# A change to a kernel

A Trainium2 kernel in raw Bass. Each change is traced through the code before it is run; then its result is given, and at the end why.

## The inputs

From the reference program:

~~~python
D_MODEL = 2048
BATCH = 1
SEQ = 256
DEPTH = 1
NSA_HEADS = 8
NSA_KV_HEADS = 2
NSA_GROUP = NSA_HEADS // NSA_KV_HEADS
HEAD_DIM = 128
NSA_DIM = NSA_HEADS * HEAD_DIM
NSA_KV_DIM = NSA_KV_HEADS * HEAD_DIM
CMP_BLOCK = 32
CMP_STRIDE = 16
SEL_BLOCK = 64
SEL_TOPK = 16
WINDOW = 512
WIN_Q_BLOCK = 128
SEL_Q_BLOCK = 64
ROPE_THETA = 10000.0
FORCE_SCORE = 1e9
DN_HEADS = 8
DN_HEAD_DIM = 128
DN_DIM = DN_HEADS * DN_HEAD_DIM
DN_CHUNK = 64
CONV_K = 4
D_FF = -(-(8 * D_MODEL) // (3 * 256)) * 256
NORM_EPS = 1e-6
NEG_INF = -1e30
IN_SPLITS = (NSA_DIM, 6 * NSA_KV_DIM, 3 * NSA_HEADS, 3 * DN_DIM, DN_DIM, DN_HEADS, DN_HEADS, 2 * D_MODEL)
N_IN = sum(IN_SPLITS)
D_MIX = D_MODEL
RWKV_HEAD = 64
RWKV_WIDTH = D_MIX // 2
RWKV_HEADS = RWKV_WIDTH // RWKV_HEAD
DECAY_LORA = 64
AAA_LORA = 64
GATE_LORA = 160
GN_EPS = 64e-5
QK_NOPE = 128
QK_ROPE = 64
V_HEAD = 128
MLA_WIDTH = D_MIX - RWKV_WIDTH
MLA_HEADS = MLA_WIDTH // V_HEAD
Q_LORA = 512
KV_LORA = 512
Q_BLOCK = 128
CONV_W = 3
def setup_inputs(seed=0):
    out = dict(first_inputs(seed))
    for name, value in second_inputs(seed + 1).items():
        if name != "x":
            out[name + "_2"] = value
    return out
def setup_inputs(seed=0):
    import zlib
    import numpy as np
    out = dict(_drawn_inputs(seed))
    spreads = {}
    factors = {'norm1_w': 3.36,
     'dn_norm_w': 6.308,
     'cmp_pe_k': 8.0,
     'cmp_pe_v': 8.0,
     'norm2_w': 3.164,
     'rwkv_w2_2': 30.72,
     'rwkv_k_k_2': 13.705,
     'rwkv_gn_w_2': 10.665,
     'rwkv_gn_b_2': 29.752,
     'mla_q_norm_g_2': 8.0,
     'mla_kv_norm_g_2': 5.349,
     'ffn_conv_b_2': 18.685,
     'rwkv_k_a_2': 2.95,
     'ffn_norm_g_2': 4.994}
    for name, (base, spread) in spreads.items():
        noise = np.random.default_rng([zlib.crc32(name.encode()), seed]).standard_normal(out[name].shape)
        drawn = base * np.exp(spread * noise) if base else spread * noise
        out[name] = jnp.asarray(drawn.astype(out[name].dtype))
    for name, factor in factors.items():
        out[name] = (out[name] * factor).astype(out[name].dtype)
    return out
~~~

## The kernel

This version passes the check below. Parts that the changes do not touch are left out, as marked.

~~~python
import itertools
from contextlib import ExitStack
import numpy as np
import concourse.bass as bass
from concourse import mybir
F32 = mybir.dt.float32
F32R = mybir.dt.float32r
I32 = mybir.dt.int32
ALU = mybir.AluOpType
ACT = mybir.ActivationFunctionType
AX = mybir.AxisListType
MUL, ADD, SUB, MAX = ALU.mult, ALU.add, ALU.subtract, ALU.max
# ... lines 13 to 26 left out
STREAMS = 2
OUT = [[0, 1, 2, 3], [8, 9, 10, 11, 12, 13, 14, 15, 4, 5, 6, 7]]
FIRST = [(0, 2), (2, 2), (4, 4), (8, 4), (12, 4)]
LAG = {"PE": 0.23, "DVE": 0.12, "ACT": 0.14, "POOL": 0.12}
LOAD = 1.28
TILE, SLIM, TILE4, TILE33, ROWS = 0.346, 0.341, 0.432, 0.23, 0.70
HIGHS, LOWS, COPY, JOIN, SCALE = 0.96, 1.145, 0.3, 0.34, 0.8
INVERSE = [("blk", ("DVE", 2.17), ("PE", 0.25)), ("inv0", ("DVE", 3.75))] \
    + [(f"inv{lev}{x}", ("PE", 0.5), ("DVE", {"3a": 0.45, "3b": 0.7, "4b": 1.1, "5b": 0.95}.get(f"{lev}{x}", 0.28)))
       for lev in range(3, 7) for x in "ab"]
GATES = [("tr", ("PE", 0.57), ("ACT", 0.25)), ("act", ("ACT", 0.26, "exp"), ("DVE", 1.1)), ("exp", ("ACT", 1.83)), ("sp", ("DVE", 1.6)),
         ("cs", ("PE", 0.42), ("ACT", 0.15), ("DVE", 0.1)), ("kdf", ("ACT", 0.15, "exp"))]
DELTA = [("tanh", ("ACT", 1.4, "exp")), ("silu", ("DVE", 1.8)), ("sq", ("ACT", 0.96)), ("ss", ("PE", 1.75), ("ACT", 1.05, "sqrt")),
         ("rec0", ("DVE", 3.27)), ("rec1", ("DVE", 3.27)), ("nrm", ("DVE", 2.8)), ("gb", ("PE", 0.87), ("ACT", 0.52, "exp"), ("DVE", 1.2)),
         ("ge", ("ACT", 2.35, "exp")), ("kk", ("PE", 1.75), ("DVE", 1.63)), ("lt", ("PE", 0.45), ("+POOL", 2.2), ("ACT", 0.5)),
         ("vk", ("PE", 0.67), ("ACT", 0.5), ("DVE", 0.95))] + INVERSE \
# ... lines 43 to 49 stand in the diff
    + [("G0", ("PE", 0.44), ("ACT", 0.2)), ("sa0", ("PE", 0.44), ("ACT", 0.24)), ("o0", ("PE", 1.32), ("ACT", 0.18), ("DVE", 0.27)),
       ("G1", ("PE", 0.66), ("ACT", 0.2)), ("sa1", ("PE", 0.44), ("ACT", 0.24)), ("o1", ("PE", 1.08), ("ACT", 0.2)),
       ("mean", ("PE", 0.43), ("ACT", 0.32)), ("var", ("PE", 0.43), ("ACT", 0.37, "sqrt")), ("fin", ("DVE", 2.12), ("+POOL", 2.6))]
ROPE1 = (("DVE", 2.9),)
ROPE = (("PE", 0.87), ("DVE", 1.95))
def turn(nk, products, last):
    small = nk < 128
    out = [("s", ("PE", 0.86 * products), ("DVE", 0.6))] * (nk // 256)
    dve = 0.75 if small else 0.5 + 0.0105 * nk
    out.append(("s", ("PE", 0.86 * products), ("DVE", dve)))
    out += [("sm1", ("ACT", 0.2 if small else 0.1 + 0.0034 * nk, "exp")), ("sm2", ("DVE", 0.75 if small else 0.5 + 0.0094 * nk))]
    out += [("t", ("PE", 0.44), ("ACT", 0.5))] * (nk // 256) + [("t", ("PE", 0.44), ("ACT", 0.5))]
    return out + ([("o", ("PE", last), ("ACT", 0.52))] if last else [])
def layout():
    at, out = 0, {}
    for name, n in [
# ... lines 66 to 71 left out
        ("w2k", 128), ("w2v", 128), ("mu", 27), ("w0", 8), ("a0", 8), ("k_k", 8), ("k_a", 8), ("r_k", 8),
# ... lines 73 to 87 left out
        self.sem, self.known, self.n, self.at = sem, known, 0, {}
    def inc(self, *name):
        self.n += 1
        if name:
            assert name not in self.at, name
            self.at[name] = self.n
        return 1
    def after(self, *name):
        return 1 if self.known is None else self.known[name]
# ... lines 97 to 104 left out
    def take(self, *dims):
        size = 1
        for d in dims:
            size *= d
        a = self.ap[:, self.at:self.at + size]
        self.at += size
        assert self.at <= self.n, (self.at, self.n)
        return a if len(dims) == 1 else shaped(a, *dims)
class Unit:
    def __init__(self, kind, key, name, kt, bank):
        self.kind, self.key, self.name, self.kt, self.bank = kind, key, name, kt, bank
# ... lines 116 to 274 left out
    def take(self, c=None, *name):
        b = self.banks[self.n % len(self.banks)]
        self.n += 1
        before = self.freed.get(b)
        self.freed[b] = (c, name)
        return b, before
# ... lines 281 to 300 left out
def arrange(main, sides):
# ... lines 302 to 313 left out
        for n, (_, _, needs) in enumerate(steps):
# ... lines 315 to 317 left out
    after_ = [(place, 0.0) for place, *_ in main["PE"]] + [(1e9, 0.0)]
    for i in reversed(range(len(main["PE"]))):
        after_[i] = main["PE"][i][0], after_[i + 1][1] + main["PE"][i][1]
# ... lines 321 to 367 left out
    while left:
# ... lines 369 to 371 left out
        here = main["PE"][at["PE"]][0] if at["PE"] < len(main["PE"]) else 1e8
        for e in engines:
            can = []
            if at[e] < len(main[e]):
                place, _, needs, _, *_ = main[e][at[e]]
                t = when(needs, e)
                if t < 1e9:
                    can.append((max(free[e], t), e != "PE" and here >= place + 1.25, 0, 0, t, None))
# ... lines 380 to 388 left out
        assert best is not None, [(e, main[e][at[e]]) for e in engines if at[e] < len(main[e])]
# ... lines 390 to 403 left out
        name, parts, _ = sides[s][n]
# ... lines 405 to 420 left out
def build(nc, known=None):
# ... lines 422 to 433 left out
    for _, _, kt, cl in blocks:
# ... lines 435 to 437 left out
    with ctx:
# ... lines 439 to 474 left out
        ps = [ctx.enter_context(nc.psum_tensor(f"ps{i}", [128, 512], F32)) for i in range(8)]
# ... lines 476 to 505 left out
        def C(name, a=0, b=None):
            at, n = cols[name]
            return cst[:, at + a:at + (n if b is None else b)]
# ... lines 509 to 567 left out
        lw = [lw0, lw12[:, 0:1024], lw12[:, 1024:2048]]
        cos_at = u_at + ar.at
        cos2, sin2 = ar.take(SEQ), ar.take(SEQ)
        lh = ar.take(4, SEQ)
# ... lines 572 to 578 left out
        for _ in range(STREAMS):
            w = {}
            w["raw"] = [ar.take(3, 257) for _ in range(2)]
            a0 = ar.at
# ... lines 583 to 695 left out
        before = {}
# ... lines 697 to 699 left out
        for m, (name, _, kt, cl) in enumerate(blocks):
# ... lines 701 to 715 left out
        for m in range(M + 3):
# ... lines 717 to 730 left out
            work["ACT"].append((m - 0.5, COPY * (len(own) + later.count("mg") + later.count("up")), [("end", u.i) for u in own] + [("data", u.i) for u in p.ends.get(m - 2, []) if u.kind == "mg"],
                                [("free" if one_half(u) else "half", u.i) for u in own] + [("data", u.i) for u in own if one_half(u) and u not in scaled], "exp" if mixed else None))
            work["DVE"].append((m - 0.5, sum(JOIN if u.kind == "wout" or slim(u) else 2 * JOIN + 0.1 if sums_x(u) or u.kind == "up" else JOIN for u in then) + JOIN * later.count("up"),
                                [("end" if sums_x(u) else "half", u.i) for u in then], [("free", u.i) for u in then]))
            work["POOL"].append((m - 0.5, SCALE * len(scaled), [("free", u.i) for u in scaled], [("data", u.i) for u in scaled]))
            work["POOL"].append((m, 0.0, [("used", m - 1)] if 0 < m <= M else [], []))
# ... lines 737 to 743 left out
            work["DVE"].append((m, LOWS * n + hold, [("hi", x)], [("lo", x), ("parts", m)]))
# ... lines 745 to 772 left out
        def raw_of(q):
            return ws[q % STREAMS]["raw"][q // STREAMS % 2]
# ... lines 775 to 809 left out
        def _(e):
            def mm(out, l, r, start, stop):
                return e.matmul(out, l, r, start=start, stop=stop)
# ... lines 813 to 963 left out
            def invert(pc, vc_, take, X, XT, LT, Y, tag):
# ... lines 965 to 968 left out
                mm(ps[b][:, 0:196], C("B8"), rows_.rearrange("p i k -> p (i k)"), True, True).then_inc(pc.sem, pc.inc("blk", tag))
                yield "blk"
                for lev in range(3, 7):
# ... lines 972 to 981 left out
                    i.then_inc(pc.sem, pc.inc("ia", lev, tag))
# ... lines 983 to 992 left out
                    i.then_inc(pc.sem, pc.inc("ib", lev, tag))
                    yield f"inv{lev}b"
            def turns(rota):
                def take(c, *name):
                    b, before = rota.take(c, *name)
                    if before is not None:
                        e.wait_ge(before[0].sem, before[0].after(*before[1]))
                    return b
                return take
            def deltanet():
                take = turns(Rota([5, 6, 7]))
                for g in range(4):
# ... lines 1005 to 1024 left out
                    i.then_inc(dpe.sem, dpe.inc("kk", g))
# ... lines 1026 to 1029 left out
                    yield "kk"
# ... lines 1031 to 1143 left out
                            for h in range(4):
                                p_ = PT[m][:, h, :] if m else PT[0][0:16, h, :]
                                t = mm(ps[b][:, 128 * h:128 * h + 128], v, p_, m == 0 and h == 0, m == len(pt) - 1 and h == 3)
                        t.then_inc(npe.sem, npe.inc("o", n))
                        yield "o"
            def rwkv(s):
                w = ws[s]
                pc, ac, vc_, qc = rpe[s], ract[s], rdve[s], rpool[s]
                take = turns(Rota([3 + 2 * s, 4 + 2 * s]))
                AR, Bt, Kt = w["AR"], w["B"], w["K"]
                P1, P2, Vp, SAp, G, Br, Kr, S = [w[n] for n in ("P1", "P2", "Vp", "SAp", "G", "Br", "Kr", "S")]
                X, XT, Y = w["X"], w["XT"], w["Y"]
                E, F, yc = w["E"], w["rk"], w["X"].rearrange("p a b -> p (a b)")[:, 0:256]
                sq = w["X"].rearrange("p a b -> p (a b)")[:, 256:512]
# ... lines 1158 to 1172 stand in the diff
                    mm(ps[b][:, 0:256], bones, E, True, True).then_inc(pc.sem, pc.inc("kk", q))
                    yield "kk"
                    b = take(vc_, "bon", q)
                    e.wait_ge(qc.sem, qc.after("rk", q))
                    mm(ps[b][:, 0:256], bones, F, True, True).then_inc(pc.sem, pc.inc("rk", q))
                    yield "rk"
                    b = take(ac, "kr", q)
                    e.wait_ge(vc_.sem, vc_.after("ab", q))
                    tr(ps[b][:, 0:128], v[:, 0:128])
                    tr(ps[b][:, 128:256], v[:, 128:256])
                    mm(ps[b][:, 256:384], Bt[:, 0:128], ident, True, True)
                    mm(ps[b][:, 384:512], Kt[:, 0:128], ident, True, True).then_inc(pc.sem, pc.inc("rows", q))
                    yield "rows"
                    for x, src in ((1, Bt), (2, Kt)):
                        bs = [take(vc_, "p", x, h, q) for h in range(2)]
                        for c in range(2):
                            for h in range(2):
                                hr_ = slice(64 * h, 64 * h + 64)
                                t = mm(ps[bs[h]][:, 256 * c:256 * c + 256], src[hr_, 128 * c:128 * c + 128],
                                       AR[hr_, c, :, :].rearrange("p a b -> p (a b)"), True, True)
                        t.then_inc(pc.sem, pc.inc("p", x, q))
                        yield f"p{x}"
                    yield from invert(pc, vc_, take, X, XT, P1[:, :, 0:128], Y, q)
                    e.wait_ge(vc_.sem, vc_.after("x", 6, q))
                    e.wait_ge(ac.sem, ac.after("kr", q))
                    for c in range(2):
                        b = take(ac, "G", c, q)
                        if c == 1:
                            e.wait_ge(vc_.sem, vc_.after("S", q))
# ... lines 1202 to 1205 left out
                        t.then_inc(pc.sem, pc.inc("G", c, q))
                        yield f"G{c}"
                        b = take(ac, "sa", c, q)
                        e.wait_ge(ac.sem, ac.after("G", c, q))
# ... lines 1210 to 1212 left out
                        t.then_inc(pc.sem, pc.inc("sa", c, q))
                        yield f"sa{c}"
                        b = take(ac, "yc", c, q)
                        e.wait_ge(ac.sem, ac.after("sa", c, q))
# ... lines 1217 to 1222 left out
                        t.then_inc(pc.sem, pc.inc("o", c, q))
                        if c == 0:
# ... lines 1225 to 1228 left out
                            t.then_inc(pc.sem, pc.inc("S", q))
                        yield f"o{c}"
                    b = take(vc_, "yr", q)
                    e.wait_ge(ac.sem, ac.after("yc", 1, q))
                    mm(ps[b][:, 0:256], C("centre"), yc, True, True).then_inc(pc.sem, pc.inc("mean", q))
                    yield "mean"
                    b = take(ac, "rs", q)
                    e.wait_ge(ac.sem, ac.after("sq", q))
                    mm(ps[b][:, 0:256], bones, sq, True, True).then_inc(pc.sem, pc.inc("var", q))
# ... lines 1238 to 1257 left out
            def mla(s):
                take = turns(Rota([(7, 2)[s]]))
                for n in range(s, 4, 2):
# ... lines 1261 to 1267 left out
                    for a0 in range(0, 4, per):
                        b = take(adve, "s", n, a0)
                        o = shaped(ps[b][:, :], per, nk)
                        for h in range(a0, a0 + per):
                            x = 4 * a + h
                            mm(o[:, h - a0, :], qn[:, x, 128 * i:128 * i + 128], kn[:, x, 0:nk], True, False)
                            t = mm(o[:, h - a0, :], qp[:, x // 2, 128 * i:128 * i + 128], kpe[:, x % 2, 0:nk], False, True)
                        t.then_inc(ape.sem, ape.inc("s", n, a0))
# ... lines 1276 to 1294 left out
            weave(main(), [Side(n, places["PE"][n], g) for n, g in (
# ... lines 1296 to 1298 left out
        def _(e):
            def copy(out, i, scale=1.0):
                return e.activation(out, i, ACT.Copy, scale=scale)
            def taken_in(tag, t):
                if tag == "final_g":
                    copy(flat[:, t, :], xT[:, t, :], scale=C(tag, t, t + 1)).then_inc(mact.sem, mact.inc("hh", tag, t))
                else:
                    copy(hh[:, t, :], xT[:, t, :], scale=C(tag, t, t + 1)).then_inc(mact.sem, mact.inc("hh", tag, t))
                if tag in ("norm2", "ffn_g") and t < 12:
                    copy(aside[:, t, :], xT[:, t, :], scale=C(tag, t, t + 1)).then_inc(mact.sem, mact.inc("aside", tag, t))
                if t >= 2:
                    e.wait_ge(mpool.sem, mpool.after("acc", tag, max(1, t - 2)))
                if tag == "attn_g":
                    e.activation(sqs[:, t % 2, SEQ:2 * SEQ], xT[:, t, :], ACT.Square, scale=C("normf", t, t + 1))\
                        .then_inc(mact.sem, mact.inc())
                e.activation(sqs[:, t % 2, 0:SEQ], xT[:, t, :], ACT.Square).then_inc(mact.sem, mact.inc("sq", tag, t))
            def root(tag, before=None):
# ... lines 1316 to 1318 left out
                e.activation(rtmp if tag == "attn_g" else rs, ps[7][:, 0:SEQ], ACT.Sqrt, scale=1.0 / DM, bias=C("eps"))\
                    .then_inc(mact.sem, mact.inc("rt", tag))
            def high_of_y(block_, t):
# ... lines 1322 to 1326 left out
                else:
                    for s in range(STREAMS):
# ... lines 1329 to 1333 left out
                    else:
                        for s in range(STREAMS):
                            e.wait_ge(rpe[s].sem, rpe[s].after("lw", 6 + s))
                copy(split_tiles(y_high[block_][t], 2), yT[:, t:t + 2, :]).then_inc(mact.sem, mact.inc("yh", block_, t))
            def evac0(u):
# ... lines 1339 to 1350 left out
                if u.kind in ("vs", "vw"):
                    e.wait_ge(gact.sem, gact.after("rcol"))
                    for i in range(2):
                        c = copy((vs if u.kind == "vs" else vw)[:, i, :], ps[u.bank][:, SEQ * i:SEQ * i + SEQ], scale=rcol[:, i:i + 1])
                        c.then_inc(mact.sem, mact.inc("free", u.i) if i else mact.inc())
                    return
                if u.kind == "uv":
                    a = key[0]
                    copy(vm[:, :, 256 * a:256 * a + 256], shaped(ps[u.bank][:, :], 2, SEQ)).then_inc(mact.sem, mact.inc("free", u.i))
                    return
                if u.kind in ("cmpkc", "cmpvc"):
                    if u.kind == "cmpvc":
                        e.wait_ge(npe.sem, npe.after("x", "kc"))
                    copy(hidT[0:33, :], ps[u.bank][0:33, 0:128]).then_inc(mact.sem, mact.inc("free", u.i))
# ... lines 1365 to 1394 left out
                elif u.kind == "rw":
                    q, j = key
                    if q >= 2 * STREAMS:
                        e.wait_ge(rpe[q % STREAMS].sem, rpe[q % STREAMS].after("rows", q - 2 * STREAMS))
# ... lines 1399 to 1402 left out
                copy(place_of(u), src).then_inc(mact.sem, mact.inc("free" if one_half(u) else "half", u.i))
            def evac1(u):
# ... lines 1405 to 1410 left out
                elif u.kind == "mg":
                    t = key[0] * 16 + key[1]
                    e.wait_ge(mpool.sem, mpool.after("sc", u.i))
                    e.activation(sg[t % 4], sg[t % 4], ACT.Tanh, scale=0.5).then_inc(mact.sem, mact.inc("sig", t))
                elif u.kind == "up" and key[0] == 1:
                    e.wait_ge(mdve.sem, mdve.after("m", key[1]))
                    copy(mixh[:, key[1], :], mixT[:, key[1], :]).then_inc(mact.sem, mact.inc("mixh", key[1]))
            def evac2(u):
                if u.kind == "gate" and u.key[0] == 2:
                    tanh_of(u)
                elif u.kind == "fup":
# ... lines 1422 to 1424 left out
                    copy(ah[:, at, :], alF[:, at, :]).then_inc(mact.sem, mact.inc("ah", f, t))
            def tanh_of(u):
# ... lines 1427 to 1431 left out
                e.activation(tb[:, t % 4, :], cb[:, t % 4, :], ACT.Tanh, scale=0.5)\
                    .then_inc(mact.sem, mact.inc("tanh", u.i))
            def split(m):
# ... lines 1435 to 1442 left out
                copy(high[:, g:g + n], ring[:, o:o + n]).then_inc(hi.sem, hi.inc(m))
            def main():
                e.wait_ge(s_c0, 16)
                copy(sg[1][:, 0:1], C("eps")).then_inc(mact.sem, mact.inc())
                for i, (a, n) in enumerate(FIRST):
                    e.wait_ge(s_x[i], 16)
                    for t in range(a, a + n):
                        copy(hh[:, t, :], xT[:, t, :], scale=C("norm1", t, t + 1)).then_inc(mact.sem, mact.inc("hh", "norm1", t))
# ... lines 1451 to 1459 left out
                for m in range(M + 3):
# ... lines 1461 to 1468 left out
                    for u in p.ends.get(m - 2, []):
                        if SUMS.get(u.i) == "attn_g":
                            e.wait_ge(mdve.sem, mdve.after("m2"))
                            e.activation(rs, rs, ACT.Sqrt, scale=1.0 / DM, bias=C("eps")).then_inc(mact.sem, mact.inc("rt2"))
# ... lines 1473 to 1485 left out
                e.activation(rcol, ps[7][:, 0:2], ACT.Sqrt, scale=1.0 / DM, bias=C("eps")).then_inc(mact.sem, mact.inc("rt", "final_g"))
            def gates():
                e.wait_ge(gpe.sem, gpe.after("gl"))
                e.wait_ge(s_cst, 16)
                copy(gl, shaped(ps[4][:, 0:256], 2, 128)[:, :, 0:40]).then_inc(gact.sem, gact.inc("gl"))
                copy(rcol, ps[4][:, 256:258]).then_inc(gact.sem, gact.inc("rcol"))
                yield "tr"
                e.wait_ge(gact.sem, gact.after("gl"))
                e.activation(gate, gl[:, :, 0:24], ACT.Tanh, scale=0.5).then_inc(gact.sem, gact.inc("gate"))
                e.activation(beta, gl[:, :, 32:40], ACT.Tanh, scale=0.5).then_inc(gact.sem, gact.inc("beta"))
                yield "act"
                e.wait_ge(gdve.sem, gdve.after("min"))
                e.activation(sp2, sp2, ACT.Exp).then_inc(gact.sem, gact.inc("exp"))
                e.activation(ea, C("a_log"), ACT.Exp).then_inc(gact.sem, gact.inc("ea"))
                e.wait_ge(gact.sem, gact.after("exp"))
                e.activation(sp2, sp2, ACT.Ln, bias=C("ones", 0, 1)).then_inc(gact.sem, gact.inc("ln"))
                yield "exp"
                gc16 = gct.rearrange("p a b -> p (a b)")
                e.wait_ge(gpe.sem, gpe.after("sums"))
                copy(gc16, ps[3][:, 0:16]).then_inc(gact.sem, gact.inc("gct"))
                copy(ngc.rearrange("p a b -> p (a b)"), ps[3][:, 0:16], scale=-1.0).then_inc(gact.sem, gact.inc("ngc"))
# ... lines 1507 to 1510 left out
            def deltanet():
# ... lines 1512 to 1515 left out
                for g in range(4):
# ... lines 1517 to 1520 left out
                    e.activation(tm, cv, ACT.Tanh, scale=0.5).then_inc(dact.sem, dact.inc("tanh", g))
                    yield "tanh"
                    e.wait_ge(ddve.sem, ddve.after("silu", g))
                    e.activation(tm[:, 0:4, :], cv[:, 0:4, :], ACT.Square, scale=0.5).then_inc(dact.sem, dact.inc("sq", g))
                    yield "sq"
                    for s in range(2):
                        b, _ = rota.take()
                        e.wait_ge(dpe.sem, dpe.after("ss", s, g))
                        e.activation(tm[:, 2 * s:2 * s + 2, :], shaped(ps[b][:, :], 2, SEQ), ACT.Sqrt,
                                     scale=(128.0, 1.0)[s], bias=C(("eps128", "eps")[s]))\
# ... lines 1531 to 1537 left out
                    for m in range(4):
                        e.activation(DT[:, m, :], DT[:, m, :], ACT.Exp, bias=col(ngc, m, g))\
                            .then_inc(dact.sem, dact.inc("dt", m, g))
                        e.activation(Dd[:, m, :], Dd[:, m, :], ACT.Exp, bias=col(gct, m, g))\
# ... lines 1542 to 1547 left out
                    copy(LTm, shaped(ps[b][:, :], 4, 128)).then_inc(dact.sem, dact.inc("lt", g))
# ... lines 1549 to 1551 left out
                    copy(Vr, shaped(ps[b][:, :], 4, 128)).then_inc(dact.sem, dact.inc("vr", g))
# ... lines 1553 to 1559 left out
                    copy(vn[:, :, 0, :], shaped(ps[b][:, 0:256], 2, 128)).then_inc(dact.sem, dact.inc("vn0", g))
# ... lines 1561 to 1563 left out
                    copy(Sd, shaped(ps[b][:, 0:256], 2, 128)).then_inc(dact.sem, dact.inc("sd", g))
# ... lines 1565 to 1568 left out
                    copy(vn[:, :, 1, :], shaped(ps[b][:, 0:256], 2, 128)).then_inc(dact.sem, dact.inc("vn1", g))
# ... lines 1570 to 1572 left out
                    e.activation(tm[:, 4:6, :], zr[g % 2], ACT.Tanh, scale=0.5).then_inc(dact.sem, dact.inc("z", g))
# ... lines 1574 to 1576 left out
                    copy(tm[:, 0:2, :], shaped(ps[b][:, :], 2, SEQ)).then_inc(dact.sem, dact.inc("oc", g))
# ... lines 1578 to 1580 left out
                    e.activation(tm[:, 2:4, :], shaped(ps[b][:, :], 2, SEQ), ACT.Sqrt, scale=1.0 / 128, bias=C("eps"))\
                        .then_inc(dact.sem, dact.inc("ro", g))
                    yield "on"
            def nsa_first():
                def compress(key, is_k):
                    e.wait_ge(ndve.sem, ndve.after("g", key))
                    e.activation(hid2[:, 0:32], hid2[:, 0:32], ACT.Tanh, scale=0.7978845608028654)\
# ... lines 1588 to 1590 left out
                    if is_k:
                        copy(kc, ps[3][:, 0:32], scale=0.5).then_inc(nact.sem, nact.inc("c", key))
                    else:
                        copy(vc[0:16, :, :], shaped(ps[3][0:16, 0:256], 2, 128), scale=0.5)\
# ... lines 1595 to 1598 left out
            def nsa(s):
                for turn in range(s, 12, 2):
# ... lines 1601 to 1607 left out
                    for j in range(1 if br == 0 else i + 1):
# ... lines 1609 to 1612 left out
                        copy(PT[(br and 1 + (br - 1) * (i + 1) + j)][0:w, :, :], shaped(ps[3 + s][0:w, :], 4, 128))\
                            .then_inc(nact.sem, nact.inc("pt", turn, j))
                        yield "t"
                    if br == 2:
                        e.wait_ge(npe.sem, npe.after("o", n))
                        copy(yT[:, 4 * kv:4 * kv + 4, 128 * i:128 * i + 128], shaped(ps[3 + s][:, :], 4, 128))\
                            .then_inc(nact.sem, nact.inc("o", n))
                        yield "o"
            def lora():
                e.wait_ge(ldve.sem, ldve.after("head1"))
                e.activation(lh[:, 0, :], lh[:, 0, :], ACT.Tanh).then_inc(lact.sem, lact.inc("w"))
                e.activation(lh[:, 1:3, :], lh[:, 1:3, :], ACT.Tanh, scale=0.5).then_inc(lact.sem, lact.inc("g"))
# ... lines 1625 to 1632 left out
            def rwkv(s):
                w = ws[s]
                pc, ac, vc_, qc = rpe[s], ract[s], rdve[s], rpool[s]
                rota = Rota([3 + 2 * s, 4 + 2 * s])
                Vp, SAp, G, Br, Kr = [w[n] for n in ("Vp", "SAp", "G", "Br", "Kr")]
                LD, A, E, KK, Cc, F = [w[n] for n in ("LD", "A", "E", "KK", "C", "F")]
                yc, sq = [w["X"].rearrange("p a b -> p (a b)")[:, a:a + 256] for a in (0, 256)]
                rs = w["XT"].rearrange("p a b -> p (a b)")[:, 0:256]
                ec = 0.5 * float(np.exp(-0.5))
                for q in range(s, 8, STREAMS):
                    k = raw_of(q)[:, 1, 1:257]
                    b, _ = rota.take()
                    if q > s:
                        e.wait_ge(pc.sem, pc.after("var", q - STREAMS))
                        e.wait_ge(vc_.sem, vc_.after("yr", q - STREAMS))
                    else:
# ... lines 1649 to 1660 stand in the diff
                    copy(KK, k, scale=C("k_k", q, q + 1)).then_inc(ac.sem, ac.inc("kk1", q))
                    yield "dec"
                    b, _ = rota.take()
                    e.wait_ge(pc.sem, pc.after("kk", q))
                    e.activation(E, ps[b][:, 0:256], ACT.Sqrt).then_inc(ac.sem, ac.inc("rk", q))
                    yield "kk"
                    rota.take()
                    e.wait_ge(vc_.sem, vc_.after("em2", q))
                    e.activation(F, LD, ACT.Exp, scale=-ec).then_inc(ac.sem, ac.inc("f", q))
                    e.activation(Cc, E, ACT.Exp, scale=-ec).then_inc(ac.sem, ac.inc("c", q))
                    e.wait_ge(ac.sem, ac.after("f", q))
                    e.activation(LD, E, ACT.Exp, scale=ec).then_inc(ac.sem, ac.inc("x", q))
                    e.activation(w["em"][:, 3:4], w["em"][:, 2:3], ACT.Exp, scale=-ec).then_inc(ac.sem, ac.inc("em3", q))
                    yield "exp"
                    b, _ = rota.take()
                    e.wait_ge(pc.sem, pc.after("rows", q))
                    for h in range(2):
                        copy(Vp[:, :, h, 64 * h:64 * h + 64], shaped(ps[b][:, 0:256], 2, 128)[:, :, 64 * h:64 * h + 64])\
                            .then_inc(ac.sem, ac.inc("vp", h, q))
                    copy(Br, ps[b][:, 256:384]).then_inc(ac.sem, ac.inc("br", q))
                    copy(Kr, ps[b][:, 384:512]).then_inc(ac.sem, ac.inc("kr", q))
                    yield "rows"
                    for _ in range(4 + 1 + 2 * 4):
                        rota.take()
                    for c in range(2):
                        b, _ = rota.take()
                        e.wait_ge(pc.sem, pc.after("G", c, q))
                        copy(G, ps[b][:, 0:128]).then_inc(ac.sem, ac.inc("G", c, q))
                        yield f"G{c}"
                        b, _ = rota.take()
                        e.wait_ge(pc.sem, pc.after("sa", c, q))
                        if c:
                            e.wait_ge(pc.sem, pc.after("S", q))
                        for h in range(2):
                            hc = slice(64 * h, 64 * h + 64)
                            i = copy(SAp[:, h, hc], ps[b][:, hc], scale=-1.0)
                            i.then_inc(ac.sem, ac.inc("sa", c, q) if h else ac.inc())
                        yield f"sa{c}"
                        b, _ = rota.take()
                        e.wait_ge(pc.sem, pc.after("o", c, q))
                        copy(yc[:, 128 * c:128 * c + 128], ps[b][:, 0:128]).then_inc(ac.sem, ac.inc("yc", c, q))
# ... lines 1702 to 1705 left out
                    e.wait_ge(pc.sem, pc.after("mean", q))
                    e.activation(sq, ps[b][:, 0:256], ACT.Square).then_inc(ac.sem, ac.inc("sq", q))
                    yield "mean"
                    b, _ = rota.take()
                    e.wait_ge(pc.sem, pc.after("var", q))
                    e.activation(rs, ps[b][:, 0:256], ACT.Sqrt, scale=1.0 / 64, bias=C("eps64"))\
                        .then_inc(ac.sem, ac.inc("rs", q))
                    yield "var"
            def mla_first():
                for c in range(2):
                    e.wait_ge(ape.sem, ape.after("ss", c))
                    e.activation(yT[:, 4, :], ps[7][:, 0:SEQ], ACT.Sqrt, scale=1.0 / 512, bias=C("eps"))\
                        .then_inc(aact.sem, aact.inc("rs", c))
                    yield "lat"
            def mla(s):
                bank = (7, 2)[s]
                for n in range(s, 4, 2):
# ... lines 1723 to 1728 left out
                    for j in range(i + 1):
# ... lines 1730 to 1732 left out
                        copy(PTm[j], shaped(ps[bank][:, :], 4, 128)).then_inc(aact.sem, aact.inc("pt", n, j))
                        yield "t"
                    e.wait_ge(ape.sem, ape.after("o", n))
                    if n == 0:
                        for r in range(STREAMS):
                            e.wait_ge(rpe[r].sem, rpe[r].after("lg", 8 - STREAMS + r))
                    copy(yT[:, 8 + 4 * a:12 + 4 * a, 128 * i:128 * i + 128], shaped(ps[bank][:, :], 4, 128))\
# ... lines 1740 to 1745 left out
        def _(e):
# ... lines 1747 to 1932 left out
            def invert(pc, vc_, rota, X, XT, LT, Y, tag):
# ... lines 1934 to 1943 left out
                e.wait_ge(pc.sem, pc.after("blk", tag))
# ... lines 1945 to 1956 left out
                for lev in range(3, 7):
# ... lines 1958 to 1960 left out
                    e.wait_ge(pc.sem, pc.after("ia", lev, tag))
# ... lines 1962 to 1970 left out
                    e.wait_ge(pc.sem, pc.after("ib", lev, tag))
# ... lines 1972 to 2008 left out
            def deltanet():
                rota = Rota([5, 6, 7])
                for g in range(4):
# ... lines 2012 to 2032 left out
                    yield "nrm"
# ... lines 2034 to 2040 left out
                    e.wait_ge(dpe.sem, dpe.after("kk", g))
# ... lines 2042 to 2048 left out
                    yield "kk"
# ... lines 2050 to 2146 left out
            def nsa(s):
                scale = 128 ** -0.5
# ... lines 2149 to 2162 left out
                for turn in range(s, 12, 2):
# ... lines 2164 to 2178 left out
                    for a in range(0, 4, per):
                        e.wait_ge(npe.sem, npe.after("s", turn, a))
                        stt(S[:, a:a + per, :], shaped(ps[3 + s][:, 0:per * nk], per, nk), scale, rep(m, per), MUL, ADD)\
# ... lines 2182 to 2220 left out
            def lora():
                e.wait_ge(mpool.sem, mpool.after("sc", index[("lora", 2)]))
                for j in range(3):
                    tt(lh[:, j, :], lraw[:, j, 0:256], lraw[:, j, 1:257], SUB).then_inc(ldve.sem, ldve.inc())
                for j in range(3):
                    e.wait_ge(ldve.sem, ldve.n - 2)
                    stt(lh[:, j, :], lh[:, j, :], C("mu", 24 + j, 25 + j), lraw[:, j, 1:257], MUL, ADD)\
                        .then_inc(ldve.sem, ldve.inc())
                e.wait_ge(ldve.sem, ldve.last())
                ts1(lh[:, 3, :], lh[:, 0, :], C("head", 1, 2), MUL).then_inc(ldve.sem, ldve.inc("head1"))
                for name in ("w0", "a0", "k_a"):
# ... lines 2232 to 2236 left out
                ts(lh[:, 1:3, :], lh[:, 1:3, :], 0.5, 0.5, MUL, ADD).then_inc(ldve.sem, ldve.inc())
                ts1(lh[:, 0, :], lh[:, 0, :], C("head", 0, 1), MUL).then_inc(ldve.sem, ldve.inc("lora"))
                yield "lora2"
            def rwkv(s):
                w = ws[s]
                pc, ac, vc_, qc = rpe[s], ract[s], rdve[s], rpool[s]
                rota = Rota([3 + 2 * s, 4 + 2 * s])
                bon = w["bon"]
                LD, Cc, E, KK, A, F = [w[n] for n in ("LD", "C", "E", "KK", "A", "F")]
                AR, Bt, Kt, P1, P2, S = [w[n] for n in ("AR", "B", "K", "P1", "P2", "S")]
                X, XT, Y, em = [w[n] for n in ("X", "XT", "Y", "em")]
                yc, rs = X.rearrange("p a b -> p (a b)")[:, 0:256], XT.rearrange("p a b -> p (a b)")[:, 0:256]
                for q in range(s, 8, STREAMS):
                    r, k, v = [raw_of(q)[:, j, 1:257] for j in range(3)]
                    rota.take()
                    rota.take()
                    e.wait_ge(ac.sem, ac.after("a", q))
                    for c in range(2):
                        cs = slice(128 * c, 128 * c + 128)
                        e.tensor_tensor_scan(Cc[:, cs], LD[:, cs], ones, 0.0, ADD, ADD).then_inc(vc_.sem, vc_.inc())
                    yield "dec"
                    rota.take()
                    e.wait_ge(ac.sem, ac.after("rk", q))
                    ts1(E, E, 1e-12, MAX).then_inc(vc_.sem, vc_.inc())
                    e.wait_ge(vc_.sem, vc_.last())
                    e.reciprocal(E, E).then_inc(vc_.sem, vc_.inc())
                    e.wait_ge(vc_.sem, vc_.last())
                    tt(KK, KK, E, MUL).then_inc(vc_.sem, vc_.inc("nrm", q))
                    for c in range(2):
                        ts1(em[:, c:c + 1], Cc[:, 128 * c + 127:128 * c + 128], 0.5, MUL).then_inc(vc_.sem, vc_.inc())
                    e.wait_ge(vc_.sem, vc_.last())
                    e.wait_ge(qc.sem, qc.after("ka", q))
                    stt(A, A, 1.0, KK, ADD, MUL).then_inc(vc_.sem, vc_.inc())
                    yield "nrm"
                    for c in range(2):
                        cs = slice(128 * c, 128 * c + 128)
                        ts1(E[:, cs], Cc[:, cs], em[:, c:c + 1], SUB).then_inc(vc_.sem, vc_.inc())
                    e.wait_ge(vc_.sem, vc_.last())
                    stt(LD, E, -1.0, LD, ADD, SUB).then_inc(vc_.sem, vc_.inc())
                    tt(em[:, 2:3], em[:, 0:1], em[:, 1:2], ADD).then_inc(vc_.sem, vc_.inc("em2", q))
                    yield "em"
                    b, _ = rota.take()
                    e.wait_ge(pc.sem, pc.after("rk", q))
                    if q > s:
                        e.wait_ge(qc.sem, qc.after("y", q - STREAMS))
                    tt(bon, ps[b][:, 0:256], v, MUL).then_inc(vc_.sem, vc_.inc("bon", q))
                    yield "rk"
                    e.wait_ge(qc.sem, qc.after("k", q))
                    e.wait_ge(ac.sem, ac.after("em3", q))
                    tt(AR[:, :, 0, :], shaped(KK, 2, 128), shaped(F, 2, 128), MUL).then_inc(vc_.sem, vc_.inc())
                    tt(AR[:, :, 1, :], shaped(r, 2, 128), shaped(Cc, 2, 128), MUL).then_inc(vc_.sem, vc_.inc())
                    stt(Bt, A, 0.5, LD, MUL, MUL).then_inc(vc_.sem, vc_.inc())
# ... lines 2289 to 2291 left out
                    for x, dst in ((1, P1), (2, P2)):
                        e.wait_ge(pc.sem, pc.after("p", x, q))
# ... lines 2294 to 2299 left out
                    yield from invert(pc, vc_, rota, X, XT, P1[:, :, 0:128], Y, q)
                    for c in range(2):
# ... lines 2302 to 2304 left out
                        if c == 0:
                            b, _ = rota.take()
                            e.wait_ge(pc.sem, pc.after("S", q))
                            stt(S, ps[b][:, 0:128], em[:, 3:4], bones, MUL, MUL).then_inc(vc_.sem, vc_.inc("S", q))
# ... lines 2309 to 2311 left out
                    e.wait_ge(ac.sem, ac.after("rs", q))
# ... lines 2313 to 2350 left out
            def mla(s):
                scale = 192 ** -0.5
                bank = (7, 2)[s]
                for n in range(s, 4, 2):
# ... lines 2355 to 2363 left out
                    for a0 in range(0, 4, per):
                        e.wait_ge(ape.sem, ape.after("s", n, a0))
                        stt(S[:, a0:a0 + per, :], shaped(ps[bank][:, :], per, nk), scale, rep(m, per), MUL, ADD)\
                            .then_inc(adve.sem, adve.inc("s", n, a0))
                        if a0 + per == 4:
# ... lines 2369 to 2380 left out
            weave(main(), [Side(n, places["DVE"][n], g) for n, g in (
# ... lines 2382 to 2384 left out
        def _(e):
# ... lines 2386 to 2460 left out
            def rwkv(s):
                w = ws[s]
                qc, vc_ = rpool[s], rdve[s]
                A, f, bon, G_ = w["A"], w["rk"], w["bon"], w["g"]
                for q in range(s, 8, STREAMS):
# ... lines 2466 to 2468 left out
                    if q > s:
                        e.wait_ge(rpe[s].sem, rpe[s].after("rk", q - STREAMS))
                    e.wait_ge(ract[s].sem, ract[s].after("a", q))
                    e.tensor_scalar(f, A, 1.0, V1("k_a"), SUB, MUL).then_inc(qc.sem, qc.inc("ka", q))
                    e.wait_ge(qc.sem, qc.last())
                    tt(f, f, k, MUL).then_inc(qc.sem, qc.inc())
                    e.wait_ge(qc.sem, qc.last())
                    e.wait_ge(ract[s].sem, ract[s].after("kk1", q))
                    tt(k, k, f, ADD).then_inc(qc.sem, qc.inc("k", q))
                    e.wait_ge(qc.sem, qc.last())
                    tt(f, r, k, MUL).then_inc(qc.sem, qc.inc())
                    e.wait_ge(qc.sem, qc.last())
                    e.tensor_scalar(f, f, V1("r_k"), None, MUL).then_inc(qc.sem, qc.inc("rk", q))
                    yield "dec"
                    y = yT[:, q, :]
                    e.wait_ge(vc_.sem, vc_.after("yr", q))
                    e.tensor_scalar(y, y, V1("gn_w"), V1("gn_b"), MUL, ADD).then_inc(qc.sem, qc.inc())
                    e.wait_ge(qc.sem, qc.last())
                    tt(y, y, bon, ADD).then_inc(qc.sem, qc.inc())
                    e.wait_ge(qc.sem, qc.last())
                    e.wait_ge(ract[s].sem, ract[s].after("g", q))
                    tt(y, y, G_, MUL).then_inc(qc.sem, qc.inc("y", q))
                    yield "fin"
            weave(main(), [Side(n, places["POOL"][n], g) for n, g in (
# ... lines 2493 to 2523 left out
def constants(inp):
# ... lines 2525 to 2533 left out
    I, J = i[:, None], i[None, :]
# ... lines 2535 to 2567 left out
    for name, key in (("norm1", "norm1_w"), ("norm2", "norm2_w"), ("normf", "norm_f_w"), ("attn_g", "attn_norm_g_2"),
                      ("ffn_g", "ffn_norm_g_2"), ("final_g", "final_norm_g_2"), ("w0", "rwkv_w0_2"),
                      ("a0", "rwkv_a0_2"), ("k_k", "rwkv_k_k_2"), ("k_a", "rwkv_k_a_2"), ("r_k", "rwkv_r_k_2"),
# ... lines 2571 to 2589 left out
    _, known, _ = build(_bacc.Bacc("TRN2", target_bir_lowering=False, num_devices=1))
    specs, _, total = build(nc, known)
# ... lines 2592 to 2618 left out
~~~

## The check

Each version is built for the chip and then run in the instruction-level simulator with its race detector on. The run must end, and the outputs must be finite and agree with the reference within bounds. A version can fail by a data race, a semaphore race, a deadlock, NaN or inf, wrong values, a read of memory that it has not written, or a refusal by the build. The simulator fills memory that was never written with NaN and refuses most reads of bytes that still belong to an earlier tile.

## Change 1, to the kernel above

~~~diff
--- before.py
+++ after.py
@@ -43,7 +43,7 @@
     + [("r0", ("PE", 0.44), ("ACT", 0.28)), ("s", ("PE", 0.44), ("ACT", 0.28)), ("kgs", ("PE", 0.44), ("DVE", 0.9)),
        ("r1", ("PE", 0.44), ("ACT", 0.28)), ("z", ("+ACT", 0.55, "exp"), ("+DVE", 0.62)), ("o", ("PE", 1.34), ("ACT", 0.52), ("POOL", 1.1)),
        ("on", ("PE", 0.87), ("ACT", 0.6, "sqrt")), ("fin", ("DVE", 4.8))]
-RECUR = [("lw", ("PE", 1.75), ("ACT", 0.9, "exp")), ("dec", ("+DVE", 0.88), ("+POOL", 4.8), ("ACT", 0.62)),
+RECUR = [("lw", ("PE", 1.3), ("ACT", 0.9, "exp")), ("dec", ("+DVE", 0.88), ("+POOL", 4.8), ("ACT", 0.62)),
          ("kk", ("PE", 0.43), ("ACT", 0.32, "sqrt")), ("nrm", ("DVE", 3.0)), ("em", ("DVE", 1.2)), ("exp", ("ACT", 1.03, "exp")),
          ("rk", ("PE", 0.43), ("DVE", 0.34)), ("ar", ("DVE", 1.34)), ("rows", ("PE", 0.7), ("ACT", 0.65)),
          ("p1", ("PE", 1.07), ("DVE", 1.2)), ("p2", ("PE", 1.07), ("+DVE", 1.2))] + INVERSE \
@@ -1158,15 +1158,14 @@
                 for q in range(s, 8, STREAMS):
                     pcs = slice(128 * q, 128 * q + 128)
                     v = raw_of(q)[:, 2, 1:257]
-                    b = take(ac, "a", q)
+                    b, b2 = take(ac, "ld", q), take(ac, "g", q)
                     if q == s:
                         e.wait_ge(ldve.sem, ldve.after("lora"))
                         e.wait_ge(s_lw, 32)
-                    mm(ps[b][:, 0:256], lw[0][:, pcs], lh[:, 0, :], True, True)
-                    mm(ps[b][:, 256:512], lw[0][:, pcs], lh[:, 3, :], True, True).then_inc(pc.sem, pc.inc("lw", q))
-                    b = take(ac, "g", q)
-                    mm(ps[b][:, 0:256], lw[1][:, pcs], lh[:, 1, :], True, False)
-                    mm(ps[b][:, 0:256], lw[2][:, pcs], lh[:, 2, :], False, True).then_inc(pc.sem, pc.inc("lg", q))
+                    mm(ps[b][:, 0:256], lw[0][0:64, pcs], lh[0:64, 0, :], True, True)
+                    mm(ps[b2][:, 0:256], lw[0][64:128, pcs], lh[64:128, 3, :], True, True).then_inc(pc.sem, pc.inc("lw", q))
+                    mm(ps[b2][:, 256:512], lw[1][:, pcs], lh[:, 1, :], True, False)
+                    mm(ps[b2][:, 256:512], lw[2][:, pcs], lh[:, 2, :], False, True).then_inc(pc.sem, pc.inc("lg", q))
                     yield "lw"
                     b = take(ac, "rk", q)
                     e.wait_ge(ac.sem, ac.after("kk", q))
@@ -1649,12 +1648,12 @@
                         e.wait_ge(ldve.sem, ldve.after("k_a"))
                     e.wait_ge(pc.sem, pc.after("lw", q))
                     e.activation(LD, ps[b][:, 0:256], ACT.Tanh, scale=0.5, bias=C("w0", q, q + 1)).then_inc(ac.sem, ac.inc("ld", q))
-                    e.activation(A, ps[b][:, 256:512], ACT.Tanh, scale=0.5, bias=C("a0", q, q + 1)).then_inc(ac.sem, ac.inc("a", q))
                     b, _ = rota.take()
+                    e.activation(A, ps[b][:, 0:256], ACT.Tanh, scale=0.5, bias=C("a0", q, q + 1)).then_inc(ac.sem, ac.inc("a", q))
                     e.wait_ge(pc.sem, pc.after("lg", q))
                     if q > s:
                         e.wait_ge(qc.sem, qc.after("y", q - STREAMS))
-                    copy(w["g"], ps[b][:, 0:256]).then_inc(ac.sem, ac.inc("g", q))
+                    copy(w["g"], ps[b][:, 256:512]).then_inc(ac.sem, ac.inc("g", q))
                     yield "lw"
                     e.wait_ge(xpool.sem, xpool.after("mix", q))
                     e.activation(E, k, ACT.Square, scale=C("k_k", q, q + 1)).then_inc(ac.sem, ac.inc("kk", q))
~~~

### Trace

1. Hunks in the diff's order.
   - `RECUR`: the PE cost of `"lw"` goes from 1.75 to 1.3. This is a number for the placement of side work.
   - PE `rwkv`: both takes move to the front. `b` is freed by `ac "ld"` and `b2` by `ac "g"`. The products with `lh[:, 0]` and `lh[:, 3]` become 64-row products on partitions 0:64 and 64:128. The second goes to `ps[b2][:, 0:256]`, and the gate pair goes to `ps[b2][:, 256:512]`.
   - ACT `rwkv`: `A` is now read from the second bank at 0:256, after `rota.take()` and before the wait on `"lg"`. `w["g"]` is read from 256:512 of that bank.

2. Cost table. The step keeps its parts, `("PE", ..), ("ACT", ..)`, and the PE and ACT `rwkv` generators still yield `"lw"` once per trip. Only placement can move. `arrange` orders PE, ACT, DVE and POOL work by need, and most of its lines are left out, so no fault can be read from this number.

3. Rotation. For s = 0 the rota is banks [3, 4]; for s = 1 it is [5, 6]. At q = 0, `"ld"` takes bank 3 and `"g"` takes bank 4. `"rk"` then takes 3, `"bon"` takes 4, and `"kr"` takes 3. ACT takes once before the `LD` read (3) and once before the `A` read (4), which agrees. The number of takes per q is unchanged, so the middle trip q = 4 and the last q = 6 keep the same agreement between the engines. `b` and `b2` always differ, because the rota has two banks and the takes are consecutive.

4. Is each bank free before its next writer? The take for `"rk"` at q finds `(ac, "ld", q)` as the earlier user and waits for it. The only reader of bank `b` is now `e.activation(LD, ps[b][:, 0:256], ...)`, which carries `ac.inc("ld", q)`. The take for `"bon"` waits on `ac.after("g", q)`. ACT issues the `A` read before the `g` copy, and the Trainium skill states that ScalarE's queue is strict FIFO. The counting semaphore reaches the value of `"g"` only after the increments of `ld`, `a` and `g`. Both reuses are covered.

5. Can the earlier take of `"g"` lock up? At q = 2 the last two takes of q = 0 are `(vc_, "yr", 0)` and `(ac, "rs", 0)`. Both belong to the end of q = 0. ACT issues `rs` before its work for q = 2, and it needs only `"var"`, which PE issued earlier. DVE's `yr` needs `rs`. Nothing there waits on `"lw"` of q = 2, and at q = 0 there is no earlier user. No cycle appears.

6. Are the short products legal and equal? Stationary `lw[0][0:64, pcs]` and moving `lh[0:64, 0, :]` share partitions 0:64; the other pair shares 64:128. Row starts of 0 and 64 are allowed, and the output is [128, 256] fp32, half a bank. `lh[:, 3]` is made by `ts1(lh[:, 3, :], lh[:, 0, :], C("head", 1, 2), MUL)` before ACT's tanh, and `lh[:, 0]` is later multiplied by `C("head", 0, 1)`. If the head columns select partitions 0:64 and 64:128, the dropped halves contributed zeros. The definition of `head` is left out, while the two LoRA ranks of 64 fit that layout. Values are not the visible trouble.

7. Does `pc.inc("lw", q)` still cover both products? It sits on the second, and the skill states that matmuls complete in program order. The two short products are in different row tiles, but they write different banks, 3 and 4, so the row-tile collision rule is not met between them. The gate pair that follows in bank 4 uses all 128 rows, with TensorE program order between the writes.

8. Accumulation bits in `b2`. The first gate product has start True, which clears the bits of the whole bank but not its data. The `A` product at 0:256 is a complete single group by then. The second gate product accumulates at 256:512, where the first set the bits. The numbers stay right.

9. What orders ACT's `A` read against the gate products? PE issues, with no wait between them:
   `mm(ps[b2][:, 0:256], ...).then_inc(pc.sem, pc.inc("lw", q))`
   `mm(ps[b2][:, 256:512], lw[1]..., True, False)`
   `mm(ps[b2][:, 256:512], lw[2]..., False, True).then_inc(... "lg" ...)`
   ACT issues: wait `"lw"`, read `ps[b]` into `LD`, read `ps[b][:, 0:256]` (now bank `b2`) into `A`, then wait `"lg"`. With q = 0, suppose `"lw"` stands at 1 and `"lg"` at 2. ACT starts its two reads at value 1, and the `A` read on bank 4 needs nothing more. PE at value 1 is already writing bank 4, columns 256:512.

10. Does anything else separate them? In the old form `A` came from bank 3 while the gate pair wrote bank 4, so the early read was in another bank. Now the later `e.wait_ge(pc.sem, pc.after("lg", q))` stands after the `A` read and protects only the `g` copy. PE has no wait on `ac "ld"` or `ac "a"` before the gate pair; its next take waits only afterwards. The `LD` activation delays the read but is no ordering with PE. All 128 partitions are used on both sides, so the quadrants coincide. The skill's PSUM page says that two engines on one bank and quadrant collide even at disjoint columns, and that a guard must be by bank. The same pair occurs at every q, in banks 4 and 6.

11. Remaining consumers. DVE and POOL wait on `ac.after("a", q)`, which is still incremented on the `A` write. The later `"lw"` and `"lg"` waits keep their names. The `qc "y"` wait still precedes the overwrite of `w["g"]`. These do not add a fault.

12. Weighing. The builder has no visible reason to refuse, the waits form no cycle, and the values would come out right if the reads did not collide. The fault met first is the unordered PE write and ACT read of the same PSUM bank, already in the first trip of each stream. It shares no bytes, so it surfaces only if the detector compares banks, and the statement of the check counts a bank conflict as a race. The forecast is a data race at the `A` activation against the `lg` matmuls.

Verdict before the run: it fails with a data race (chance of passing: 13 in 100).

### Result

The version failed with a data race.

~~~text
PsumBankConflict: PSUM bank conflict (core 0): Activation READ(ps4) and the earlier PE WRITE(ps4) both use PSUM bank 4, partitions 0-31, and nothing orders them: the earlier instruction is PE instruction #11574 and engine Activation is only synchronized with PE instructions through #11572.
Prior Instruction I-12837 :  PE Matmult out=[dt.float32@ps4_set+256:[[512, 128], [1, 256]]] in=[dt.float32@U_57_set+2304:[[22912, 128], [1, 256]], dt.float32@yT_56_set+3072:[[4096, 128], [1, 128]]] start_tensor_calc=False stop_tensor_calc=True tile_size=(128, 128) tile_position=(0, 0)  update:S[s_rw0_pe]++1
Current Instruction I-25880 : ACT Activation out=[dt.float32@U_57_set+7958:[[22912, 128], [1, 256]]] in=[dt.float32@ps4_set:[[512, 128], [1, 256]], dt.float32@cst_49_set+2790:[[3022, 128], [1, 1]], 0.5, 0] func=ActivationFunctionType.Tanh  update:S[s_rw0_act]++1
~~~

## Trying a fix

Step 9 found this fault: PE #11574 is the second `"lg"` product, writing `ps4` from column 256, while Activation's `A` read of `ps4` is synchronized only through #11572, the `"lw"` product. The repair makes the `A` read wait for `"lg"` in both streams.

~~~diff
--- before.py
+++ after.py
@@ -1650,6 +1650,6 @@
                     e.activation(LD, ps[b][:, 0:256], ACT.Tanh, scale=0.5, bias=C("w0", q, q + 1)).then_inc(ac.sem, ac.inc("ld", q))
                     b, _ = rota.take()
+                    e.wait_ge(pc.sem, pc.after("lg", q))
                     e.activation(A, ps[b][:, 0:256], ACT.Tanh, scale=0.5, bias=C("a0", q, q + 1)).then_inc(ac.sem, ac.inc("a", q))
-                    e.wait_ge(pc.sem, pc.after("lg", q))
                     if q > s:
                         e.wait_ge(qc.sem, qc.after("y", q - STREAMS))
~~~

The wait now stands before both ACT reads of the second bank, and PE's next writer of that bank waits for `"g"`. PE issues the gate pair without needing ACT's `"a"`, so no cycle arises, and no increment count changes. What remains is the value of the 64-row products, which rests on the left-out `head` columns, and any fault in that form that the conflict hid. Both look less likely than a pass. Chance of passing: 88 in 100.

The patched version passed the check.

The patched version passes, which confirms the missing wait and the 64-row products' values; it was not run on a chip. The moved wait cures the fault for the gate products of both streams. It gives up the overlap of the `A` read with those products. A PE wait on `ac.after("a", q)` before the first of them would also order the pair. It is untested here, and whether such a wait could lock up rests on the placement of the side work in `arrange`, most of which is left out.

## Why change 1 failed

The deciding rule is the PSUM page's, in the Trainium skill: TensorE writing and ScalarE reading one bank × quadrant collide even at disjoint columns, so the guard must be by bank and quadrant, and both instructions here use all four quadrants. Before the change, the separate banks of `"a"` and `"g"` protected these lines. A chip would be harmed when the accesses overlap in time: status 1004 and mostly wrong data in the read. Not run there.

The trace in hindsight. The forecast was right; steps 9 and 10 decided it. One detail of step 10 is false: "The same pair occurs at every q, in banks 4 and 6". One trip makes 5 + 4 + 9 + 6 + 1 + 2 = 27 takes, counting the one for `"S"` that DVE prints, so the two banks swap on each trip: stream 0 has its pair in bank 4 at q = 0 and bank 3 at q = 2, stream 1 in 6 and then 5. The conflict still recurs each trip. Step 6 rested on the left-out `head` columns; the patched version keeps the 64-row products and passes, which settles that doubt. Step 2 rested on left-out lines of `arrange`. Step 12's doubt about comparing banks is settled by the message. Its clause "the statement of the check counts a bank conflict as a race" is false: the printed check names data races and semaphore races but no bank conflict, and only the message and the result show that one is reported as a race.

To carry over. When a matmul result is moved into a PSUM bank that later matmuls also write, check that the reader's wait covers every write to that bank in the quadrants it reads, or that those writes wait for the reader, even where the columns are disjoint.
